# A change to a kernel

A Trainium2 kernel in raw Bass. Each change is traced through the code before it is run; then its result is given, and at the end why.

## The inputs

From the reference program:

~~~python
D_MODEL = 1024
BATCH = 1
SEQ = 256
DEPTH = 1
GLA_HEADS = 4
GLA_DK = 64
GLA_DV = 128
GLA_GATE_RANK = 16
GLA_GATE_TEMP = 16.0
GLA_CHUNK = 64
SWA_HEADS = 8
SWA_KV_HEADS = 2
SWA_HEAD_DIM = 64
SWA_WINDOW = 128
SWA_BLOCK = 128
PEER_HEADS = 8
PEER_N_KEYS = 128
PEER_N_EXPERTS = PEER_N_KEYS * PEER_N_KEYS
PEER_QUERY_DIM = 256
PEER_TOPK = 16
PEER_TOKEN_BLOCK = 128
RMS_EPS = 1e-6
GLA_QK_WIDTH = GLA_HEADS * GLA_DK
GLA_WIDTH = GLA_HEADS * GLA_DV
SWA_WIDTH = SWA_HEADS * SWA_HEAD_DIM
SWA_KV_WIDTH = SWA_KV_HEADS * SWA_HEAD_DIM
MIX_WIDTH = GLA_WIDTH + SWA_WIDTH
IN_WIDTH = 2 * GLA_QK_WIDTH + GLA_WIDTH + GLA_GATE_RANK + GLA_WIDTH + SWA_WIDTH + 2 * SWA_KV_WIDTH
DEPTH_2 = 2
N_HEADS = 8
HEAD_DIM = D_MODEL // N_HEADS
Q_LORA = 256
KV_LORA = 128
IDX_HEADS = 8
IDX_DIM = 64
IDX_TOPK_MAX = 256
N_KV_GROUPS = 2
HEADS_PER_GROUP = N_HEADS // N_KV_GROUPS
CMP_LEN = 32
CMP_STRIDE = 16
CMP_HID = 256
SLC_BLK = 64
N_SLC_MAX = 16
WIN = 512
D_FF = 4 * D_MODEL
Q_BLK = 128
def setup_inputs(seed=0):
    out = dict(first_inputs(seed))
    for name, value in second_inputs(seed + 1).items():
        if name != "x":
            out[name + "_2"] = value
    return out
def setup_inputs(seed=0):
    import zlib
    import numpy as np
    out = dict(_drawn_inputs(seed))
    spreads = {}
    factors = {'norm2_g': 3.291,
     'b_gla_alpha': 2.944,
     'gla_norm_g': 3.818,
     'swa_norm_g': 3.269,
     'g_attn_2': 2.708,
     'g_mlp_2': 15.709,
     'a_g_q_lat_2': 3.11,
     'a_g_kv_lat_2': 8.0,
     'a_g_k_idx_2': 3.164,
     'g_kv_shared_2': 200.0,
     'cmp_pos_k_2': 28.37,
     'g_final_2': 175.449,
     'cmp_pos_v_2': 64.0}
    for name, (base, spread) in spreads.items():
        noise = np.random.default_rng([zlib.crc32(name.encode()), seed]).standard_normal(out[name].shape)
        drawn = base * np.exp(spread * noise) if base else spread * noise
        out[name] = __import__('jax').numpy.asarray(drawn.astype(out[name].dtype))
    for name, factor in factors.items():
        out[name] = (out[name] * factor).astype(out[name].dtype)
    return out
~~~

## The kernel

This version passes the check below. Parts that the changes do not touch are left out, as marked.

~~~python
from contextlib import ExitStack
import concourse.bass as bass
from concourse import mybir
ALU = mybir.AluOpType
ACT = mybir.ActivationFunctionType
F32 = mybir.dt.float32
BF16 = mybir.dt.bfloat16
F32R = mybir.dt.float32r
U32 = mybir.dt.uint32
I32 = mybir.dt.int32
AX = mybir.AxisListType.X
P = 128
T = 256
TT = T // P
D = 1024
# ... lines 16 to 19 left out
GH, GK, GV, CHUNK, SUB = 4, 64, 128, 64, 16
# ... lines 21 to 24 left out
SH, SD = 8, 64
PH, NKEY, TOPK = 8, 128, 16
NH, HD = 8, 128
IH, IDIM, ITOP = 8, 64, 64
QL = 256
NB = 32
CL, CS, NCMP = 32, 16, 15
HID = 256
FF = 4096
BROW = 384
_COUNTS = [("w_in", 18), ("w_out", 8), ("peer_q", 16), ("peer_u", 128),
           ("peer_v", 128), ("a_in", 4), ("uq", 2), ("q_idx", 1), ("uk", 1), ("uv", 1), ("a_o", 8), ("mlp0", 64),
           ("kv", 8), ("kv_t", 4), ("w1k", 8), ("w1v", 8), ("w2", 1), ("b_in", 8), ("b_o", 8), ("mlp1", 64)]
SLOT, _n = {}, 0
for _name, _k in _COUNTS:
    SLOT[_name] = _n
    _n += _k
# ... lines 42 to 47 stand in the diff
for _name, _k in _USES:
    USE[_name] = _n
    _n += _k
SPLIT, _n = {}, 0
for _name, _k in _COUNTS:
    if _name in ("w_out", "peer_q", "peer_u", "peer_v", "a_o", "mlp0", "kv", "b_in", "b_o", "mlp1"):
        SPLIT[_name] = _n
        _n += _k
XSPLIT = {n: i for i, n in enumerate(["w_out", "peer", "a_o", "mlp0", "kv", "b_in", "b_o", "mlp1"])}
KV_TILES = (0, 1, 2, 3, 4, 5, 8, 9, 6, 7, 10, 11)
BODY = 8
_COLS = [("b_ada", 48), ("n1", 8), ("n2", 8), ("b_alpha", 2), ("gla_g", 4), ("swa_g", 4), ("fin", 8),
         ("attn", 16), ("mlp", 16), ("q_lat", 2), ("kv_lat", 1), ("k_idx", 1), ("kv_sh", 8), ("fin2", 8),
         ("pos_k", 32), ("pos_v", 32)]
COL, _n = {}, 0
for _name, _k in _COLS:
    COL[_name] = _n
# ... lines 65 to 75 left out
        for k in ("swa", "dsa", "nsa")}
OUTNO = []
for _u in UNITS:
    OUTNO.append((OUTNO[-1] if OUTNO else -1) + (1 if _u[4] else 0))
SEMS = """inputs_loaded consts_made casts_made c_silu ada_used chain_dve chain_act chain_pool slots_used evacs alr_psum
alr_copied z_psum squares sums roots normed la_parts ex_ready ex_done gla_ops kl_psum kl_copied gla_scores
# ... lines 82 to 88 stand in the diff
cmp_t_copied out_ready out_stored""".split()
def build(nc, xT_d, c_d, cols_d, ada_d, weights_d, small_d, alpha_d, keys_d, relb_d, onehot_d, sinks_d, out_d):
    ctx = ExitStack()
    with ctx:
        place = {"next": -(-nc.sbuf_base // 64) * 64}
        def sb(name, shape, dt=F32, offset=None):
            size = {F32: 4, F32R: 4, BF16: 2}[dt]
            for k in shape[1:]:
                size *= k
            assert offset is not None or place["next"] + size <= nc.sbuf_usable_end
            if offset is None:
                offset = place["next"]
                place["next"] += -(-size // 64) * 64
            where[name] = offset
            return nc.alloc_sbuf_tensor_at(name, shape, dt, offset=offset)
        where = {}
# ... lines 105 to 109 left out
        ring_hi = sb("ring_hi", [P, 2, D], F32R)
        big = sb("big", [P, NKEY, T])
        XT = sb("XT", [P, C, T])
        Xh, Xl = sb("Xh", [P, C, T], F32R), sb("Xl", [P, C, T], F32R)
        scr = sb("scr", [P, 2 * D])
        sq = sb("sq", [P, C, T])
        R = sb("R", [P, 3 * T])
        tk = sb("tk", [P, 2304])
        ones = sb("ones", [P, P])
        ident = sb("ident", [P, P])
        iota = sb("iota", [P, P])
        zeros = sb("zeros", [P, T], BF16)
        cols = sb("cols", [P, NCOL])
# ... lines 123 to 129 stand in the diff
        at = {"front": 0, "back": 0}
        def area(part, *dims):
            n = 1
            for d in dims:
                n *= d
            v = bigf[:, at[part]:at[part] + n]
            at[part] += -(-n // 16) * 16
            assert at[part] <= NKEY * T
            if len(dims) == 2:
                v = v.rearrange("p (a b) -> p a b", b=dims[1])
            elif len(dims) == 3:
                v = v.rearrange("p (a b c) -> p a b c", b=dims[1], c=dims[2])
# ... lines 142 to 159 stand in the diff
        qg, kg = area("front", HP, T), area("front", HP, T)
        rs = area("front", GH, T)
        qs, ks = area("front", 4, T), area("front", T)
        vg, vs = area("front", TT, GH, P), area("front", TT, P)
        zb, zab, zln, la = (area("front", HP, T) for _ in range(4))
        B = area("front", HP, T)
# ... lines 166 to 193 left out
        KV = area("back", 12, T)
# ... lines 195 to 209 left out
        HTb = area("back", C, T)
        act_h, act_l = area_r("act_h", 4, T), area_r("act_l", 4, T)
        pacc = ctx.enter_context(nc.psum_tensor("pacc", [P, C, T], F32))
        paccf = pacc[:, :, :].rearrange("p a b -> p (a b)")
# ... lines 214 to 219 stand in the diff
        def column(name, i=0):
            return cols[:, COL[name] + i:COL[name] + i + 1]
        def strided(view, dims):
            a = view.ap
            return bass.AP(tensor=view.tensor, offset=view.offset, ap=[list(a[0])] + [list(d) for d in dims])
        def spread(keys):
            a = keys.ap
            return bass.AP(tensor=keys.tensor, offset=keys.offset, ap=[list(a[0]), [1, 4], [0, P]])
        def score_psum(u):
# ... lines 229 to 234 stand in the diff
            return paccf[rows, (1024, 0)[w % 2]:(1024, 0)[w % 2] + P]
        def keys_of(u):
            return P if UNITS[u][1] == 0 else T
        def tick(g, per_round, base):
            return base if g is None else g * per_round + base
        halves = (slice(0, 512), slice(512, D))
        def split_high(act, name, k, g=None):
            n = SLOT[name] + k
            act.wait_ge(slot_full[n % RING], tick(g, BODY // RING * 16, 16 * (n // RING + 1)))
            act.wait_ge(s["slots_used"], tick(g, BODY, n - 1))
            for half in halves:
                nc.scalar.activation(ring_hi[:, n % 2, half], ring[:, n % RING, half], ACT.Copy).then_inc(s["split_hi"], 1)
        def split_low(eng, api, name, k, g=None):
            n = SLOT[name] + k
            for j, half in enumerate(halves):
                eng.wait_ge(s["split_hi"], tick(g, 2 * BODY, 2 * (SPLIT[name] + k) + j + 1))
                api.tensor_tensor(ring_lo[:, n % RING, half], ring[:, n % RING, half],
                                  ring_hi[:, n % 2, half], ALU.subtract).then_inc(s["split_lo"], 1)
        block = ctx.enter_context(nc.Block())
        @block.sync
        def _(sp):
            for k in range(RING):
                sp.dma_start(ring[:, k, :], weights_d[k, :, :]).then_inc(slot_full[k], 16)
            with sp.Fori(1, NSLOT // RING) as g:
                for k in range(RING):
                    sp.wait_ge(s["slots_used"], g * RING + (k + 1 - RING))
                    sp.dma_start(ring[:, k, :], weights_d[bass.ds(g * RING + k, 1), :, :].rearrange("a p n -> (a p) n"))\
                        .then_inc(slot_full[k], 16)
            sp.wait_ge(s["out_ready"], 1)
            sp.dma_start(out_d, sq[:, :, :].rearrange("p a b -> p (a b)")).then_inc(s["out_stored"], 16)
            sp.wait_ge(s["out_stored"], 16)
        @block.gpsimd
        def _(pool):
            n = [0]
            def step(ins):
                n[0] += 1
                ins.then_inc(s["chain_pool"], 1)
                pool.wait_ge(s["chain_pool"], n[0])
# ... lines 273 to 288 left out
            nc.gpsimd.affine_select(out=ndist, in_=ndist, compare_op=ALU.is_ge, fill=NEG, base=-1,
                                    pattern=[[1, T]], channel_multiplier=-1).then_inc(s["consts_made"], 1)
            with pool.Fori(1, MOD // ARING) as g:
                for k in range(ARING):
# ... lines 293 to 320 stand in the diff
                src = bass.AP(tensor=row_dram.tensor, offset=h * P * BROW + P - 1, ap=[[BROW - 1, P], [1, T]])
                pool.dma_start(Bt[:, h, :], src).then_inc(s["bias_loaded"], 16)
            pool.dma_start(small, small_d[:, :, 16:48]).then_inc(s["bias_loaded"], 16)
            step(nc.gpsimd.memset(cmask, 1.0))
# ... lines 325 to 344 left out
        def _(pe):
            mm = nc.tensor.matmul
            def wait_slot(n):
                pe.wait_ge(slot_full[n % RING], 16 * (n // RING + 1))
            def project(n, e, rhs):
                wait_slot(n)
                if e >= 2:
                    pe.wait_ge(s["evacs"], e - 1)
# ... lines 353 to 355 left out
                last.then_inc(s["slots_used"], 1)
            def project_tokens(n, e, lhs):
                wait_slot(n)
                pe.wait_ge(s["evacs"], e - 1)
# ... lines 360 to 363 left out
                last.then_inc(s["slots_used"], 1)
            def norm_sum(k, chunks=C):
                pe.wait_ge(s["squares"], k)
                for c in range(chunks):
                    last = mm(pn[:, 0:T], ones[:, :], sq[:, c, :], start=(c == 0), stop=(c == chunks - 1))
                last.then_inc(s["sums"], 1)
            def split_ready(name, k, half, g):
                pe.wait_ge(s["split_lo"], tick(g, 2 * BODY, 2 * (SPLIT[name] + k) + half + 1))
            def three(out, n, w, xh, xl, start, stop):
                mm(out, ring_hi[:, n % 2, w], xh, start=start, stop=False, skip_group_check=True)
                mm(out, ring_hi[:, n % 2, w], xl, start=False, stop=False, skip_group_check=True)
                return mm(out, ring_lo[:, n % RING, w], xh, start=False, stop=stop, skip_group_check=True)
            def up_slot(name, k, e, g, per_round, x=None):
                n = SLOT[name] + k
                pe.wait_ge(s["evacs"], tick(g, per_round, e - 1))
                for c in range(C):
                    if c % 4 == 0:
                        split_ready(name, k, c // 4, g)
                        if x is not None:
                            pe.wait_ge(s["x_split"], 2 * XSPLIT[x] + c // 4 + 1)
                    last = three(entry(e), n, slice(c * P, (c + 1) * P), Xh[:, c, :], Xl[:, c, :], c == 0, c == C - 1)
                last.then_inc(s["slots_used"], 1)
            def down_slot(name, k, xh, xl, g):
                n = SLOT[name] + k
                for m in range(C):
                    if m % 4 == 0:
                        split_ready(name, k, m // 4, g)
                    last = three(pacc[:, m, :], n, slice(m * P, (m + 1) * P), xh, xl, False, False)
                last.then_inc(s["slots_used"], 1)
            def attend(kind, query, keys, values, extra=None):
# ... lines 394 to 408 left out
                def products(u):
# ... lines 410 to 497 left out
            mm(pn[:, :], ones[:, :], sq[:, 2:4, :], start=True, stop=True).then_inc(s["sums"], 1)
# ... lines 499 to 516 left out
            def key_scores(i):
                pe.wait_ge(s["evacs"], USE["peer_q"] + i + 1)
                if i >= 4:
                    pe.wait_ge(s["peer_copied"], i - 3)
                for tt in range(TT):
                    last = mm(paccf[:, i % 4 * 512 + tt * P:i % 4 * 512 + (tt + 1) * P], sq[:, i % 4, tt * P:(tt + 1) * P],
                              keysT[:, (i % 2) * P:(i % 2 + 1) * P], start=True, stop=True)
                last.then_inc(s["peer_scored"], 1)
            for i in range(2 * PH):
                up_slot("peer_q", i, USE["peer_q"] + i, None, 0, "peer" if i == 0 else None)
# ... lines 527 to 533 stand in the diff
            for tt in range(TT):
                for q in range(3):
# ... lines 536 to 555 stand in the diff
                              skip_group_check=True)
                return last
            def close_acc():
                for b in range(2 * 4):
# ... lines 560 to 571 stand in the diff
            pe.wait_ge(s["normed"], NORM["attn0"])
            for i in range(4):
                project(SLOT["a_in"] + i, USE["a_in"] + i, HTb)
            pe.wait_ge(s["bias_loaded"], 16 * (NH + 1))
            for tt in range(TT):
# ... lines 577 to 579 left out
            last.then_inc(s["widx_psum"], 1)
# ... lines 581 to 584 left out
            mm(pm[:, :], ones[:, :], sq[:, 2:4, :], start=True, stop=True).then_inc(s["sums"], 1)
            pe.wait_ge(s["normed"], NORM["lat"])
            for i in range(2):
# ... lines 588 to 593 left out
                last.then_inc(s["slots_used"], 1)
            n, e = SLOT["q_idx"], USE["q_idx"]
            wait_slot(n)
            pe.wait_ge(s["evacs"], e)
# ... lines 598 to 601 left out
            last.then_inc(s["slots_used"], 1)
# ... lines 603 to 610 left out
            last.then_inc(s["slots_used"], 1)
            pe.wait_ge(s["evacs"], e + 2)
# ... lines 613 to 629 left out
            last.then_inc(s["slots_used"], 1)
            for i in range(C):
                up_slot("a_o", i, USE["a_o"] + i, None, 0, "a_o" if i == 0 else None)
            def mlp(name):
# ... lines 634 to 637 left out
                pe.wait_ge(s["x_split"], 2 * XSPLIT[name] + 2)
# ... lines 639 to 653 left out
            for kv in range(2):
                for i in range(8):
# ... lines 656 to 660 left out
                    last.then_inc(s["slots_used"], 1)
# ... lines 662 to 677 left out
            last.then_inc(s["slots_used"], 1)
# ... lines 679 to 713 left out
        def _(act):
            n = [0]
            def step(ins):
                n[0] += 1
                ins.then_inc(s["chain_act"], 1)
                act.wait_ge(s["chain_act"], n[0])
            def f(out, in_, func, **k):
                return nc.scalar.activation(out, in_, func, **k)
# ... lines 722 to 734 left out
            def attend(kind, out_of):
# ... lines 736 to 750 left out
                def outs(u):
                    if UNITS[u][5]:
                        rows, dst = out_of(u)
# ... lines 754 to 764 left out
            for dst, src in ((cs, c_d.partition_broadcast(P)), (XT[:, :, :], xT_d), (cols[:, :], cols_d), (walr, small_d[:, :, 0:16]),
                             (walpha[0:16, :], alpha_d), (keysT, keys_d), (relb[0:NB, :], relb_d),
                             (oneh[0:NB, :], onehot_d), (sinks[:, :], sinks_d.partition_broadcast(P))):
                act.dma_start(dst, src).then_inc(s["inputs_loaded"], 16)
# ... lines 769 to 772 left out
            for h in range(NH):
                act.wait_ge(s["row_psum"], h + 1)
                f(brow[:, h, :], (pm, pn)[h % 2][:, 0:BROW], ACT.Copy).then_inc(s["row_copied"], 1)
# ... lines 776 to 779 left out
            f(alr[0:16, :], pm[0:16, 0:T], ACT.Copy).then_inc(s["alr_copied"], 1)
# ... lines 781 to 787 left out
            for i in range(18):
                e = USE["w_in"] + i
                src = entry(e)
# ... lines 791 to 811 left out
            f(kp, kp, ACT.Exp, scale=inv).then_inc(s["ex_done"], 1)
            act.wait_ge(s["kl_psum"], 1)
            f(klT, paccf[:, 512:1024].rearrange("p (a b c) -> p a b c", a=HP, b=TT), ACT.Copy).then_inc(s["kl_copied"], 1)
            act.wait_ge(s["intra_psum"], 1)
            for par in range(2):
                dst = og.rearrange("p h (a b t) -> p h a b t", a=2, b=2)[:, :, :, par, :]
# ... lines 818 to 824 left out
            f(Rg[:, 512:1024], pn[:, :], ACT.Sqrt, scale=1.0 / GV, bias=eps[:, 0:1]).then_inc(s["roots"], 1)
# ... lines 826 to 841 left out
            act.wait_ge(s["x_ready"], 1)
# ... lines 843 to 847 left out
            def scores_copy(i):
                act.wait_ge(s["peer_scored"], i + 1)
                if i >= 4:
                    act.wait_ge(s["peer_read"], i - 3)
                f(scr[:, i % 4 * T:(i % 4 + 1) * T], paccf[:, i % 4 * 512:i % 4 * 512 + T], ACT.Copy)\
                    .then_inc(s["peer_copied"], 1)
            for i in range(2 * PH):
# ... lines 855 to 858 left out
                evac(SLOT["peer_q"] + i, sq[:, i % 4, :], entry(USE["peer_q"] + i))
                if i >= 2:
                    scores_copy(i - 2)
            scores_copy(2 * PH - 2)
# ... lines 863 to 882 stand in the diff
            Rl = R[:, 0:768].rearrange("p (q t) -> p q t", q=3)
            for tt in range(TT):
# ... lines 885 to 904 stand in the diff
            act.wait_ge(s["x_ready"], 3)
            squares(XT[:, :, :], sq[:, :, :])
            root(NORM["attn0"])
            for i in range(4):
                evac(SLOT["a_in"] + i, (cq[:, 0, :], cq[:, 1, :], ckv, ki)[i], entry(USE["a_in"] + i))
            act.wait_ge(s["evacs"], USE["a_in"] + 4)
# ... lines 911 to 913 left out
            act.wait_ge(s["widx_psum"], 1)
            f(wi, pm[:, 0:TT * IH].rearrange("p (a b) -> p a b", a=TT), ACT.Copy,
              scale=float(IH) ** -0.5 * float(IDIM) ** -0.5).then_inc(s["widx_copied"], 1)
            act.wait_ge(s["sums"], NORM["lat"])
            f(R[:, 0:T], pn[:, 0:T], ACT.Sqrt, scale=1.0 / QL, bias=eps[:, 0:1])
            f(R[:, T:3 * T], pm[:, :], ACT.Sqrt, scale=1.0 / P, bias=eps[:, 0:1]).then_inc(s["roots"], 1)
            for i in range(2):
                act.wait_ge(s["slots_used"], SLOT["uq"] + i + 1)
                last = f(qT[:, 4 * i:4 * i + 4, :], pacc[:, 4 * i:4 * i + 4, :], ACT.Copy)
            last.then_inc(s["q_copied"], 1)
            act.wait_ge(s["slots_used"], SLOT["q_idx"] + 1)
            for j in range(2):
                f(qi[:, 2 * j:2 * j + 2, :], pu[:, (USE["q_idx"] + j) % 2, :].rearrange("p (a b) -> p a b", a=2), ACT.Copy)\
                    .then_inc(s["evacs"], 1)
            act.wait_ge(s["ckv_psum"], 1)
            f(ckvT, pn[:, 0:T].rearrange("p (a b) -> p a b", a=TT), ACT.Copy).then_inc(s["ckv_copied"], 1)
            act.wait_ge(s["slots_used"], SLOT["uk"] + 1)
            f(qa, pacc[:, :, :], ACT.Copy, scale=float(HD) ** -0.5).then_inc(s["qabs_copied"], 1)
# ... lines 932 to 939 left out
            act.wait_ge(s["slots_used"], SLOT["uv"] + 1)
# ... lines 941 to 943 left out
            def mlp(name, x_no, tiles):
                act.wait_ge(s["x_ready"], x_no)
# ... lines 946 to 949 left out
                def hidden_tile(k, g=None):
                    j, done = k % 4, (k // BODY) * 4 + k % 4
                    act.wait_ge(s["slots_used"], tick(g, BODY, SLOT[name] + k + 1))
                    f(relu_t[:, j, :], entry(USE[name] + j), ACT.Relu).then_inc(s["evacs"], 1)
                    act.wait_ge(s["evacs"], tick(g, 4, USE[name] + done + 1))
                    f(act_t[:, j, :], relu_t[:, j, :], ACT.Square).then_inc(s["act_f32"], 1)
                    act.wait_ge(s["act_f32"], tick(g, 4, tiles + done + 1))
                    f(act_h[:, j, :], act_t[:, j, :], ACT.Copy).then_inc(s["act_hi"], 1)
# ... lines 958 to 971 left out
            act.wait_ge(s["x_ready"], 5)
# ... lines 973 to 983 left out
            for kv in range(2):
                act.wait_ge(s["slots_used"], SLOT[("w1k", "w1v")[kv]] + 8)
                f(hgelu[0:2 * NCMP, kv, :], (pm, pn)[kv][0:2 * NCMP, 0:HID], ACT.Gelu_apprx_tanh).then_inc(s["hid_gelu"], 1)
            act.wait_ge(s["hid_psum"], 1)
            f(hid.rearrange("p a b c -> p (a b) c"),
              paccf[:, 0:P].rearrange("p (a c) -> p a c", c=32)[:, :, 0:2 * NCMP], ACT.Copy).then_inc(s["hid_copied"], 1)
            act.wait_ge(s["slots_used"], SLOT["w2"] + 1)
            f(kc, pm[:, 64:64 + 2 * NCMP], ACT.Copy).then_inc(s["kc_copied"], 1)
# ... lines 992 to 998 left out
            f(gates, pm[:, 0:TT * 24].rearrange("p (a b) -> p a b", a=TT), ACT.Exp, scale=-1.0).then_inc(s["gate_exp"], 1)
# ... lines 1000 to 1002 left out
            f(pcT, pm[:, 0:T].rearrange("p (a b) -> p a b", a=TT), ACT.Copy).then_inc(s["cmp_t_copied"], 1)
# ... lines 1004 to 1015 left out
        def _(dve):
            v = nc.vector
            n = [0]
            def step(ins):
                n[0] += 1
                ins.then_inc(s["chain_dve"], 1)
                dve.wait_ge(s["chain_dve"], n[0])
# ... lines 1023 to 1120 left out
            for par in range(2):
                dst = pm_sb.rearrange("p (a b) c d -> p a b c d", b=2)[:, :, par, :, :]
# ... lines 1123 to 1141 left out
            for par in range(2):
                src = paccf[:, 512 + par * 512:1024 + par * 512].rearrange("p (a t) -> p a t", a=2)[:, :, CHUNK:T]
                dst = ogh[:, :, par, CHUNK:T]
# ... lines 1145 to 1153 left out
            v.tensor_tensor(og, og, rs, ALU.mult).then_inc(s["gla_done"], 1)
# ... lines 1155 to 1169 left out
            v.tensor_copy(stats[:, 0:1], stats[:, 0:1]).then_inc(s["normed"], 1)
            x_low("w_out", os_, 1)
            def residual(name, gate=None):
                for i in range(C):
# ... lines 1174 to 1176 left out
                    dve.wait_ge(s["slots_used"], SLOT[name] + i + 1)
                    if gate is None:
                        v.tensor_tensor(XT[:, i, :], entry(e), XT[:, i, :], ALU.add).then_inc(s["evacs"], 1)
                    else:
                        v.scalar_tensor_tensor(XT[:, i, :], entry(e), gate(i), XT[:, i, :], ALU.mult, ALU.add)\
                            .then_inc(s["evacs"], 1)
                dve.wait_ge(s["evacs"], USE[name] + C)
                v.tensor_copy(stats[:, 0:1], stats[:, 0:1]).then_inc(s["x_ready"], 1)
# ... lines 1185 to 1194 left out
            lists = tk[:, 1536:2304].rearrange("p (q a c) -> p q a c", q=3, a=TT)
            sqf = sq[:, :, :].rearrange("p a b -> p (a b)")
# ... lines 1197 to 1210 left out
            for i in range(2 * PH):
                h, half = i // 2, i % 2
                dve.wait_ge(s["peer_copied"], i + 1)
                best16([(scr[:, i % 4 * T + tt * P:i % 4 * T + (tt + 1) * P], vv[:, tt, half, h, :], iu[:, tt, half, h, :],
                         sqf[:, 1024 + tt * P:1024 + (tt + 1) * P]) for tt in range(TT)]).then_inc(s["peer_read"], 1)
                dve.wait_ge(s["peer_read"], i + 1)
            step(v.tensor_copy(tk[:, 512:1024], tk[:, 512:1024].bitcast(U32)))
            cand = scr[:, :]
            for tt in range(TT):
                a = strided(tk[:, tt * 256:tt * 256 + 1], [[16, PH], [1, 16], [0, 16]])
                b = strided(tk[:, tt * 256 + 128:tt * 256 + 129], [[16, PH], [0, 16], [1, 16]])
                step(v.tensor_tensor(cand.rearrange("p (a b c) -> p a b c", a=PH, b=16), a, b, ALU.add))
                step(best16([(cand[:, h * 256:(h + 1) * 256], gs[:, tt, h, :], ci[:, tt, h, :],
                              sqf[:, h * 256:(h + 1) * 256]) for h in range(PH)]))
            cif = tk[:, 1280:1536].bitcast(U32)
# ... lines 1226 to 1241 stand in the diff
            v.tensor_tensor(g3, g3, strided(mx[:, 0:1], [[1, 16], [0, 16]]), ALU.subtract).then_inc(s["gate_logits"], 1)
            dve.wait_ge(s["gates_exp"], 1)
            step(v.tensor_reduce(mx, g3, AX, ALU.add))
            step(v.reciprocal(mx, mx))
# ... lines 1246 to 1284 stand in the diff
                                              ALU.mult, ALU.add)
            last.then_inc(s["x_ready"], 1)
            dve.wait_ge(s["x_ready"], 2)
            scaled(XT, XT, [column("fin", c) for c in range(C)], NORM["fin"]).then_inc(s["x_ready"], 1)
            dve.wait_ge(s["x_ready"], 3)
            v.tensor_copy(stats[:, 0:1], stats[:, 0:1]).then_inc(s["normed"], 1)
# ... lines 1291 to 1299 left out
            for i in range(TT * IH):
# ... lines 1301 to 1303 left out
                if i % IH:
                    dve.wait_ge(s["rel_added"], i)
                    v.scalar_tensor_tensor(score[:, tt, 0:L], rel[:, i % 4, 0:L], wi[:, tt, h:h + 1], score[:, tt, 0:L],
                                           ALU.mult, ALU.add).then_inc(s["rel_added"], 1)
# ... lines 1308 to 1311 left out
            for r in range(ITOP // 8):
                for tt in range(TT):
                    L = (tt + 1) * P
                    src = score if r == 0 else work
                    last = v.max(top8[:, tt, :], src[:, tt, 0:L])
                step(last)
                for tt in range(TT):
                    L = (tt + 1) * P
                    src = score if r == 0 else work
# ... lines 1321 to 1327 left out
            def dsa_bias(u, S, ps):
# ... lines 1329 to 1331 left out
                v.tensor_tensor(S, S, selb[:, tt, 0:L], ALU.add).then_inc(s["att_biased"], 1)
# ... lines 1333 to 1337 left out
            def mlp_out(name, k):
# ... lines 1339 to 1341 left out
                def hidden_low(k, g=None):
                    done = (k // BODY) * 4 + k % 4 + (0 if name == "mlp0" else FF // P)
                    dve.wait_ge(s["act_hi"], tick(g, 4, done + 1))
# ... lines 1345 to 1359 left out
                dve.wait_ge(s["acc_done"], k)
                v.tensor_tensor(XT[:, :, :], pacc[:, :, :], XT[:, :, :], ALU.add).then_inc(s["x_ready"], 1)
                dve.wait_ge(s["x_ready"], 5 if name == "mlp0" else 7)
            mlp_out("mlp0", 2)
            step(scaled(HS, XT, [column("kv_sh", c) for c in range(C)], NORM["attn1"]))
            v.tensor_copy(stats[:, 0:1], stats[:, 0:1]).then_inc(s["hs_ready"], 1)
# ... lines 1366 to 1374 left out
            dve.wait_ge(s["evacs"], USE["kv"] + 4)
            for kv in range(2):
                for g in range(2):
                    src = strided(KV[:, 2 * kv + g, 0:1], [[1, CL], [CS, NCMP]])
# ... lines 1379 to 1384 left out
            for j in range(2):
                for g in range(2):
                    src = strided(hid[:, 1, j, g * NCMP:g * NCMP + 1], [[0, 4], [1, NCMP]])
# ... lines 1388 to 1434 left out
def kernel(**inputs):
# ... lines 1436 to 1446 left out
    w_out = a["w_out"][0]
    w_out = np.concatenate([w_out[:512], w_out[512:].reshape(SH, SD, D)[pair].reshape(512, D)])
# ... lines 1449 to 1502 left out
~~~

## The check

Each version is built for the chip and then run in the instruction-level simulator with its race detector on. The run must end, and the outputs must be finite and agree with the reference within bounds. A version can fail by a data race, a semaphore race, a deadlock, NaN or inf, wrong values, a read of memory that it has not written, or a refusal by the build. The simulator fills memory that was never written with NaN and refuses most reads of bytes that still belong to an earlier tile. The race detector takes semaphore waits and drains, with what follows from them, as order. Queue order serves between TensorE's matmuls and transposes, except in the row-tile case below; on another engine it does not order a compute instruction's write after an earlier compute instruction's read, whatever the distance. It also counts as data races, when nothing orders them, two engines on one PSUM bank and 32-partition quadrant, reads included; two matmuls from different row tiles of one tiling mode into one bank and quadrant; and two Pool instructions in which different Q7 cores both read or both write the same 16 partitions, the cores being counted from each operand's start partition. A wait on an engine's compute instruction covers its earlier compute instructions. Most reads of SBUF or PSUM bytes last written under another tensor's name are refused, padding included.

## Change 1, to the kernel above

~~~diff
--- before.py
+++ after.py
@@ -42,6 +42,8 @@
 NSLOT = _n
 MOD = 6 * C
 ARING = 4
+GATED_FROM = 40
+GROUPS = T // 4
 _USES = [("w_in", 18), ("w_out", 8), ("peer_q", 16), ("peer_u", 128), ("a_in", 4), ("q_idx", 2), ("a_o", 8),
          ("mlp0", 32), ("kv", 12), ("b_in", 8), ("b_o", 8), ("mlp1", 32)]
 USE, _n = {}, 0
@@ -82,7 +84,7 @@
 gla_scores_masked state_psum states_ready intra_psum inter_psum intra_copied gla_o_ready gla_done att_scored
 att_biased att_max att_exp att_normed att_transposed att_copied att_pv att_out peer_scored peer_copied
 peer_read split_hi split_lo x_hi x_split slice_hi slice_lo act_f32 act_hi gate_logits gates_exp lists_ready
-lists_psum lists_copied first_keys onehot_a onehot_b gated products combined acc_done x_ready widx_psum
+lists_psum lists_copied ones_set onehots products combined weighted acc_done x_ready widx_psum
 widx_copied rel_psum rel_relu rel_added causal_done relb_spread row_psum row_copied row_stored bias_loaded
 bias_ready q_copied qabs_copied ckv_psum ckv_copied act_tiles hs_ready windows_ready hid_gelu hid_psum
 hid_copied hid_spread kc_copied vc_ready gate_psum gate_exp cmp_psum cmp_shifted cmp_exp cmp_ready cmp_t
@@ -123,7 +125,6 @@
         mod = sb("mod", [P, 48])
         gain = sb("gain", [P, 2 * C])
         eps = sb("eps", [P, 1])
-        first = sb("first", [P, 16])
         stats = sb("stats", [P, 16])
         sinks = sb("sinks", [P, SH])
         bigf = big[:, :, :].rearrange("p a b -> p (a b)")
@@ -142,18 +143,20 @@
             elif len(dims) == 4:
                 v = v.rearrange("p (a b c d) -> p a b c d", b=dims[1], c=dims[2], d=dims[3])
             return v
+        vh = sb("vh", [P, 2, T], F32R, where["sq"])
+        vl = sb("vl", [P, 2, T], F32R, where["sq"] + 2 * T * 4)
         def area_r(name, *dims):
             n = dims[0] * dims[1]
             offset = where["big"] + 4 * at["back"]
             at["back"] += n
             return sb(name, [P, *dims], F32R, offset)[:, :, :]
         HTf = area("front", C, T)
+        keysT = area("front", 2 * P)
         brow = area("front", NH, BROW)
         early = brow.rearrange("p a b -> p (a b)")
         Rg, Psw = early[:, 0:D], early[:, D:D + 4 * 288].rearrange("p (a b) -> p a b", b=288)
         aring = area("front", ARING, D)
         cs = area("front", D)
-        keysT = area("front", 2 * P)
         walr = area("front", C, 16)
         walpha = area("front", 256)
         alr = area("front", T)
@@ -214,6 +217,7 @@
         pu = ctx.enter_context(nc.psum_tensor("pu", [P, 2, 512], F32))
         pm = ctx.enter_context(nc.psum_tensor("pm", [P, 512], F32))
         pn = ctx.enter_context(nc.psum_tensor("pn", [P, 512], F32))
+        iota_ps = paccf[:, 3 * 512:3 * 512 + P]
         row_dram = nc.dram_tensor("bias_row", (NH, P, BROW), F32, kind="Internal").ap()
         def slot(n):
             return ring[:, n % RING, :]
@@ -229,6 +233,8 @@
             return (pm[:, 0:T], pn[:, 0:T], pu[:, 0, 0:T], pu[:, 1, 0:T])[u % 4]
         def entry(e):
             return pu[:, e % 2, 0:T]
+        def slab_psum(k):
+            return (paccf[:, 0:T], paccf[:, 1024:1024 + T])[k % 2] if k < GATED_FROM + GROUPS else (pm, pn)[k % 2][:, 0:T]
         def turned_psum(u):
             return paccf[:, (512, 1536)[u % 2]:(512, 1536)[u % 2] + T]
         def out_psum(w, rows):
@@ -293,28 +299,14 @@
                     pool.wait_ge(s["ada_used"], g * ARING + (k + 1 - ARING))
                     pool.dma_start(aring[:, k, :], ada_d[bass.ds(g * ARING + k, 1), :, :].rearrange("a p n -> (a p) n"))\
                         .then_inc(ada_full[k], 16)
+            pool.wait_ge(s["x_split"], 2 * XSPLIT["w_out"] + 2)
+            nc.gpsimd.memset(big[:, GATED_FROM:NKEY, :], 1.0).then_inc(s["ones_set"], 1)
             pool.wait_ge(s["slots_used"], SLOT["peer_q"])
             for i in range(2 * PH):
                 split_low(pool, nc.gpsimd, "peer_q", i)
             with pool.Fori(0, NKEY // BODY) as g:
                 for k in range(BODY):
                     split_low(pool, nc.gpsimd, "peer_u", k, g)
-            pool.wait_ge(s["lists_copied"], 1)
-            nc.gpsimd.tensor_copy(first[:, 4:8], R[:, 4:8]).then_inc(s["first_keys"], 1)
-            nc.gpsimd.memset(first[:, 0:4], 0.0).then_inc(s["onehot_a"], 1)
-            with pool.Fori(0, T // 16) as g:
-                for q in (1, 3):
-                    pool.wait_ge(s["products"], g * 4 + q)
-                    pool.wait_ge(s["first_keys"], g * 2 + (q + 1) // 2)
-                    pool.wait_ge(s["onehot_a"], g * 2 + (q + 1) // 2)
-                    nxt = (q + 2) % 4
-                    nc.gpsimd.tensor_copy(first[:, 4 * nxt:4 * nxt + 4], R[:, bass.ds(g * 16 + (q + 2) * 4, 4)])\
-                        .then_inc(s["first_keys"], 1)
-                    for k in range(4):
-                        j = q * 4 + k
-                        last = nc.gpsimd.tensor_scalar(sq[:, j // 2, j % 2 * P:(j % 2 + 1) * P], iota[:, :],
-                                                       first[:, j:j + 1], None, ALU.is_equal)
-                    last.then_inc(s["onehot_a"], 1)
             pool.wait_ge(s["x_ready"], 2)
             pool.wait_ge(s["row_stored"], 16)
             for h in range(NH):
@@ -527,7 +519,7 @@
                 if i >= 1:
                     key_scores(i - 1)
             key_scores(2 * PH - 1)
-            with pe.Fori(0, NKEY // BODY) as g:
+            with pe.Fori(0, GATED_FROM // BODY) as g:
                 for k in range(BODY):
                     up_slot("peer_u", k, USE["peer_u"] + k, g, BODY)
             pe.wait_ge(s["lists_ready"], 1)
@@ -536,20 +528,20 @@
                     bank = (pm, pn)[tt]
                     last = nc.tensor.transpose(bank[:, q * P:(q + 1) * P], tk[:, 1536 + (q * TT + tt) * P:
                                                1536 + (q * TT + tt + 1) * P], ident[:, :])
-                    if tt == 1 and q < 2:
-                        last.then_inc(s["products"], 1)
             last.then_inc(s["lists_psum"], 1)
-            with pe.Fori(0, T // 16) as g:
-                for q in range(4):
-                    if q % 2:
-                        pe.wait_ge(s["onehot_a"], g * 2 + (q + 3) // 2)
-                    pe.wait_ge(s["gated"], g * 4 + (q + 1))
-                    pe.wait_ge(s["combined"], g * 4 + (q + 1))
-                    for k in range(4):
-                        j = q * 4 + k
-                        last = mm((pm, pn)[q % 2][:, k * P:(k + 1) * P], sq[:, j // 2, j % 2 * P:(j % 2 + 1) * P],
+            with pe.Fori(GATED_FROM // BODY, (GATED_FROM + GROUPS) // BODY) as g:
+                for k in range(BODY):
+                    up_slot("peer_u", k, USE["peer_u"] + k, g, BODY)
+                    pe.wait_ge(s["onehots"], tick(g, BODY, k - GATED_FROM + 1))
+                    pe.wait_ge(s["combined"], tick(g, BODY, k - GATED_FROM + 1))
+                    for i in range(4):
+                        j = k % 4 * 4 + i
+                        last = mm((pm, pn)[k % 2][:, i * P:(i + 1) * P], sq[:, j // 2, j % 2 * P:(j % 2 + 1) * P],
                                   scr[:, j * P:(j + 1) * P], start=True, stop=True)
                     last.then_inc(s["products"], 1)
+            with pe.Fori((GATED_FROM + GROUPS) // BODY, NKEY // BODY) as g:
+                for k in range(BODY):
+                    up_slot("peer_u", k, USE["peer_u"] + k, g, BODY)
             def open_acc():
                 for b in range(2 * 4):
                     last = mm(paccf[:, b * T:(b + 1) * T], zeros[:, 0:P], zeros[:, :], start=(b % 2 == 0), stop=False,
@@ -560,12 +552,13 @@
                     last = mm(paccf[:, b * T:(b + 1) * T], zeros[:, 0:P], zeros[:, :], start=False, stop=True,
                               skip_group_check=True)
                 last.then_inc(s["acc_done"], 1)
-            pe.wait_ge(s["combined"], T // 4 + 2)
+            pe.wait_ge(s["combined"], GROUPS + 2)
+            pe.wait_ge(s["weighted"], GROUPS + 2)
             open_acc()
             with pe.Fori(0, NKEY // BODY) as g:
                 for k in range(BODY):
                     pe.wait_ge(s["slice_lo"], g * BODY + (k + 1))
-                    down_slot("peer_v", k, Xh[:, k % 2, :], Xl[:, k % 2, :], g)
+                    down_slot("peer_v", k, vh[:, k % 2, :], vl[:, k % 2, :], g)
             close_acc()
             norm_sum(NORM["fin"])
             norm_sum(NORM["attn0"])
@@ -863,20 +856,22 @@
             scores_copy(2 * PH - 1)
             act.wait_ge(s["row_stored"], 16)
             def expert_tile(k, g=None):
-                n = SLOT["peer_u"] + k
-                act.wait_ge(s["slots_used"], tick(g, BODY, n + 1))
+                act.wait_ge(s["slots_used"], tick(g, BODY, SLOT["peer_u"] + k + 1))
                 dst = big[:, k, :] if g is None else big[:, bass.ds(g * BODY + k, 1), :]
                 f(dst, entry(USE["peer_u"] + k), ACT.Gelu).then_inc(s["evacs"], 1)
+            def gated_tile(k, place, g=None):
+                act.wait_ge(s["slots_used"], tick(g, BODY, SLOT["peer_u"] + k + 1))
+                act.wait_ge(s["weighted"], tick(g, BODY, k - GATED_FROM + 1))
+                f(place, entry(USE["peer_u"] + k), ACT.Gelu).then_inc(s["evacs"], 1)
+            def value_slice(k, g=None):
+                src = big[:, k, :] if g is None else big[:, bass.ds(g * BODY + k, 1), :]
+                f(vh[:, k % 2, :], src, ACT.Copy).then_inc(s["slice_hi"], 1)
             split_high(act, "peer_u", 0)
             split_high(act, "peer_u", 1)
-            with act.Fori(0, NKEY // BODY - 1) as g:
+            with act.Fori(0, GATED_FROM // BODY) as g:
                 for k in range(BODY):
                     split_high(act, "peer_u", k + 2, g)
                     expert_tile(k, g)
-            for k in range(NKEY - BODY, NKEY):
-                if k + 2 < NKEY:
-                    split_high(act, "peer_u", k + 2)
-                expert_tile(k)
             act.wait_ge(s["gate_logits"], 1)
             f(tk[:, 1024:1280], tk[:, 1024:1280], ACT.Exp).then_inc(s["gates_exp"], 1)
             act.wait_ge(s["lists_psum"], 1)
@@ -885,20 +880,26 @@
                 last = f(Rl[:, :, tt * P:(tt + 1) * P],
                          (pm, pn)[tt][:, 0:3 * P].rearrange("p (q t) -> p q t", q=3), ACT.Copy)
             last.then_inc(s["lists_copied"], 1)
-            act.wait_ge(s["lists_copied"], 1)
-            with act.Fori(0, T // 16) as g:
-                for q in range(4):
-                    act.wait_ge(s["onehot_b"], g * 4 + (q + 1))
-                    for k in range(4):
-                        j = q * 4 + k
-                        last = f(scr[:, j * P:(j + 1) * P], scr[:, j * P:(j + 1) * P], ACT.Copy,
-                                 scale=R[:, bass.ds(g * 16 + (j + 2 * T), 1)])
-                    last.then_inc(s["gated"], 1)
-            act.wait_ge(s["combined"], T // 4 + 2)
-            with act.Fori(0, NKEY // BODY) as g:
+            with act.Fori(GATED_FROM // BODY, (GATED_FROM + GROUPS) // BODY) as g:
                 for k in range(BODY):
-                    split_high(act, "peer_v", k, g)
-                    f(Xh[:, k % 2, :], big[:, bass.ds(g * BODY + k, 1), :], ACT.Copy).then_inc(s["slice_hi"], 1)
+                    split_high(act, "peer_u", k + 2, g)
+                    gated_tile(k, slab_psum(k), g)
+            act.wait_ge(s["combined"], GROUPS + 2)
+            for k in range(GATED_FROM + GROUPS, NKEY):
+                if k + 2 < NKEY:
+                    split_high(act, "peer_u", k + 2)
+                else:
+                    value_slice(k + 2 - NKEY)
+                    split_high(act, "peer_v", k + 2 - NKEY)
+                gated_tile(k, slab_psum(k))
+            act.wait_ge(s["weighted"], NKEY - GATED_FROM + 2)
+            with act.Fori(0, NKEY // BODY - 1) as g:
+                for k in range(BODY):
+                    split_high(act, "peer_v", k + 2, g)
+                    value_slice(k + 2, g)
+            for k in range(NKEY - BODY, NKEY - 2):
+                split_high(act, "peer_v", k + 2)
+                value_slice(k + 2)
             act.wait_ge(s["x_ready"], 2)
             squares(XT[:, :, :], sq[:, :, :])
             root(NORM["fin"])
@@ -1226,16 +1227,20 @@
             step(v.tensor_scalar(tk[:, 0:256].bitcast(U32), cif, 4, None, ALU.logical_shift_right))
             step(v.tensor_scalar(tk[:, 256:512].bitcast(U32), cif, 15, None, ALU.bitwise_and))
             step(v.tensor_copy(tk[:, 0:512], tk[:, 0:512].bitcast(U32)))
+            step(v.tensor_copy(iota_ps, iota[:, :]))
             for q in range(2):
                 for tt in range(TT):
-                    oh = sqf.rearrange("p (a b) -> p a b", b=16)
-                    p_b = strided(tk[:, q * 256 + tt * P:q * 256 + tt * P + 1], [[1, P], [0, 16]])
-                    it = strided(iota[:, 0:1], [[0, P], [1, 16]])
-                    step(v.tensor_tensor(oh, p_b, it, ALU.is_equal))
-                    key = strided(tk[:, 512 + tt * 256 + q * 128:513 + tt * 256 + q * 128], [[16, PH], [0, 16], [1, 16]])
-                    oh4 = sqf.rearrange("p (a b c) -> p a b c", a=PH, b=16)
-                    step(v.tensor_tensor(oh4, oh4, key, ALU.mult))
-                    step(v.tensor_reduce(lists[:, q, tt, :], oh, AX, ALU.add))
+                    for h in range(0, PH, 4):
+                        oh = paccf[:, 0:1024].rearrange("p (a b) -> p a b", b=16)
+                        r0 = q * 256 + tt * P + h * 16
+                        p_b = strided(tk[:, r0:r0 + 1], [[1, 64], [0, 16]])
+                        it = strided(iota_ps[:, 0:1], [[0, 64], [1, 16]])
+                        step(v.tensor_tensor(oh, p_b, it, ALU.is_equal))
+                        k0 = 512 + tt * 256 + q * 128 + h * 16
+                        key = strided(tk[:, k0:k0 + 1], [[16, 4], [0, 16], [1, 16]])
+                        oh4 = paccf[:, 0:1024].rearrange("p (a b c) -> p a b c", a=4, b=16)
+                        step(v.tensor_tensor(oh4, oh4, key, ALU.mult))
+                        step(v.tensor_reduce(lists[:, q, tt, h * 16:(h + 4) * 16], oh, AX, ALU.add))
             g3 = tk[:, 1024:1280].rearrange("p (a b) -> p a b", b=16)
             mx = scr[:, 0:16]
             step(v.tensor_copy(mx, strided(tk[:, 1024:1025], [[16, TT * PH]])))
@@ -1246,39 +1251,67 @@
             v.tensor_tensor(lists[:, 2, :, :].rearrange("p a (h k) -> p (a h) k", k=16), g3,
                             strided(mx[:, 0:1], [[1, 16], [0, 16]]), ALU.mult).then_inc(s["lists_ready"], 1)
             dve.wait_ge(s["lists_copied"], 1)
-            def onehot_b(q, g=None):
-                if q % 2 == 0:
-                    keys = R[:, q * 4:q * 4 + 4] if g is None else R[:, bass.ds(g * 16 + q * 4, 4)]
-                    v.tensor_tensor(sq[:, q % 4 * 2:q % 4 * 2 + 2, :].rearrange("p a (b n) -> p (a b) n", b=2),
-                                    strided(iota[:, 0:1], [[0, 4], [1, P]]), spread(keys), ALU.is_equal)
-                r0 = T + q * 4
-                keys = R[:, r0:r0 + 4] if g is None else R[:, bass.ds(g * 16 + r0, 4)]
-                dst = scr[:, q % 4 * 512:(q % 4 + 1) * 512].rearrange("p (a b) -> p a b", a=4)
-                v.tensor_tensor(dst, strided(iota[:, 0:1], [[0, 4], [1, P]]), spread(keys), ALU.is_equal)\
-                    .then_inc(s["onehot_b"], 1)
-            def combine(q, g=None):
-                dve.wait_ge(s["products"], tick(g, 4, q + 3))
-                w = (big[:, :, q * 4:q * 4 + 4] if g is None else big[:, :, bass.ds(g * 16 + q * 4, 4)])
-                w = w.rearrange("p e t -> p t e")
-                v.tensor_tensor(w, (pm, pn)[q % 2][:, :].rearrange("p (t e) -> p t e", t=4), w, ALU.mult)\
+            def listed(q, j, g, n=4):
+                r0 = q * T + 4 * j
+                return R[:, r0:r0 + n] if g is None else R[:, bass.ds(g * 4 * BODY + (r0 - 4 * GATED_FROM), n)]
+            def first_keys(j, g=None):
+                v.tensor_tensor(sq[:, j % 4 * 2:j % 4 * 2 + 2, :].rearrange("p a (b n) -> p (a b) n", b=2),
+                                strided(iota_ps[:, 0:1], [[0, 4], [1, P]]), spread(listed(0, j, g)), ALU.is_equal)
+            def second_keys(j, g=None):
+                for i in range(4):
+                    last = v.tensor_scalar(scr[:, (j % 4 * 4 + i) * P:(j % 4 * 4 + i + 1) * P], iota_ps,
+                                           listed(1, j, g, 4)[:, i:i + 1], listed(2, j, g, 4)[:, i:i + 1],
+                                           ALU.is_equal, ALU.mult)
+                last.then_inc(s["onehots"], 1)
+            def combine(j, g=None):
+                dve.wait_ge(s["products"], tick(g, BODY, j + 1 - (GATED_FROM if g is not None else 0)))
+                w = big[:, :, j * 4:j * 4 + 4] if g is None else big[:, :, bass.ds(g * 4 * BODY + (4 * j - 4 * GATED_FROM), 4)]
+                dve.wait_ge(s["weighted"], tick(g, BODY, j + 2 - (GATED_FROM if g is not None else 0)))
+                v.tensor_tensor(w, (pm, pn)[j % 2][:, :].rearrange("p (t e) -> p e t", t=4), w, ALU.mult)\
                     .then_inc(s["combined"], 1)
+            def weigh(k, place, g=None):
+                dve.wait_ge(s["evacs"], tick(g, BODY, USE["peer_u"] + k + 1))
+                w = big[:, k, :] if g is None else big[:, bass.ds(g * BODY + k, 1), :].rearrange("p a b -> p (a b)")
+                v.tensor_tensor(w, place, w, ALU.mult).then_inc(s["weighted"], 1)
+            def slice_low(k, g=None):
+                dve.wait_ge(s["slice_hi"], tick(g, BODY, k + 1))
+                src = big[:, k, :] if g is None else big[:, bass.ds(g * BODY + k, 1), :].rearrange("p a b -> p (a b)")
+                v.tensor_tensor(vl[:, k % 2, :], src, vh[:, k % 2, :], ALU.subtract).then_inc(s["slice_lo"], 1)
             v.tensor_copy(stats[:, 0:1], stats[:, 0:1]).then_inc(s["combined"], 2)
-            onehot_b(0)
-            onehot_b(1)
-            with dve.Fori(0, T // 16 - 1) as g:
-                for q in range(4):
-                    onehot_b(q + 2, g)
-                    combine(q, g)
-            for q in range(T // 4 - 4, T // 4):
-                if q + 2 < T // 4:
-                    onehot_b(q + 2)
-                combine(q)
-            with dve.Fori(0, NKEY // BODY) as g:
+            v.tensor_copy(stats[:, 0:1], stats[:, 0:1]).then_inc(s["weighted"], 2)
+            dve.wait_ge(s["ones_set"], 1)
+            first_keys(0)
+            second_keys(0)
+            first_keys(1)
+            second_keys(1)
+            with dve.Fori(GATED_FROM // BODY, (GATED_FROM + GROUPS) // BODY - 1) as g:
                 for k in range(BODY):
-                    split_low(dve, v, "peer_v", k, g)
-                    dve.wait_ge(s["slice_hi"], g * BODY + (k + 1))
-                    v.tensor_tensor(Xl[:, k % 2, :], big[:, bass.ds(g * BODY + k, 1), :].rearrange("p a b -> p (a b)"),
-                                    Xh[:, k % 2, :], ALU.subtract).then_inc(s["slice_lo"], 1)
+                    combine(k, g)
+                    first_keys(k + 2, g)
+                    dve.wait_ge(s["combined"], tick(g, BODY, k - GATED_FROM + 3))
+                    weigh(k, slab_psum(k), g)
+                    second_keys(k + 2, g)
+            for j in range(GROUPS - BODY, GROUPS):
+                combine(j)
+                if j + 2 < GROUPS:
+                    first_keys(j + 2)
+                dve.wait_ge(s["combined"], j + 3)
+                weigh(GATED_FROM + j, slab_psum(GATED_FROM + j))
+                if j + 2 < GROUPS:
+                    second_keys(j + 2)
+            for k in range(GATED_FROM + GROUPS, NKEY):
+                if k + 2 >= NKEY:
+                    slice_low(k + 2 - NKEY)
+                    split_low(dve, v, "peer_v", k + 2 - NKEY)
+                weigh(k, slab_psum(k))
+            dve.wait_ge(s["weighted"], NKEY - GATED_FROM + 2)
+            with dve.Fori(0, NKEY // BODY - 1) as g:
+                for k in range(BODY):
+                    split_low(dve, v, "peer_v", k + 2, g)
+                    slice_low(k + 2, g)
+            for k in range(NKEY - BODY, NKEY - 2):
+                split_low(dve, v, "peer_v", k + 2)
+                slice_low(k + 2)
             dve.wait_ge(s["acc_done"], 1)
             for i in range(C):
                 last = v.scalar_tensor_tensor(XT[:, i, :], pacc[:, i, :], mod[:, 40 + i:41 + i], XT[:, i, :],
~~~

### Trace

1. Hunks in order.
- Constants: GATED_FROM=40, GROUPS=64.
- Semaphores: first_keys, onehot_a, onehot_b and gated go. ones_set, onehots and weighted come.
- SBUF: `first` goes. `vh`/`vl` alias `sq` (bytes 0-2047 and 2048-4095). `keysT` moves up behind HTf.
- PSUM: `iota_ps` is pacc bank 3. `slab_psum` is bank 0 or 2 below tile 104, then pm/pn.
- Pool: memset of big[40:128] to 1.0; its one-hot loop is removed.
- PE: peer_u split into tiles 0-39, 40-103 (with a product group each) and 104-127. peer_v reads vh/vl.
- ACT: gated tiles go into PSUM slabs; the slices and high halves of peer_v slots 0 and 1 move into steps 126 and 127.
- DVE: list building in pacc banks 0-1; new first_keys, second_keys, combine, weigh and slice_low; the low halves of peer_v 0 and 1 also move into steps 126 and 127.

2. Moved keysT. HTf takes words 0-2047, so keysT is words 2048-2303. The memset starts at word 40*256=10240 and does not touch it. The tiles over it are written after `key_scores(15)`, since peer_u follows on PE. Some area definitions are left out, so later overlap of this range cannot be decided here.

3. Memset. It waits `x_split` >= 2, the low halves of w_out. DVE waits `ones_set` before its first combine. Readers of the old attention data precede the split by the printed order; the remaining lines are left out.

4. Operand legality. The Trainium skill's PSUM page allows at most one PSUM tensor input to a VectorE instruction. `is_equal` takes tk and iota_ps; the product takes oh4 and key; combine takes pm/pn and big; weigh takes place and big. In second_keys the scalars are pointers in SBUF. Each has one PSUM tensor, and all outputs in PSUM are fp32. Legal.

5. Group counts. `combined` and `weighted` both start with +2.
- Group 0 (g=5, k=0): PE waits onehots 40+0-40+1=1 and combined 1. DVE combine(0) waits products 1 and weighted 2. weigh waits combined 3. gated_tile(40) waits weighted 1.
- Group 2: PE waits combined 3, which is combine(0), so pm is free. gated_tile(42) waits weighted 3, which is weigh(40), so bank 0 is free.
- The last loop trip g=11, k=7 gives combine 55, keys up to 57. The tail runs 56-63, with keys added up to 63.
- Column index: g*32+4k-160 is 0 at g=5, k=0. R index r0-160+g*32 is r0 itself at g=5.
The counts close.

6. Does the product order matter for values? Tile 40+j gets its gelu by weigh and each token group its gate by combine. Both multiply a base of 1.0, and the cross waits (weighted j+2, combined j+3) serialise the overlapping writes. Tiles 0-39 hold gelu already. Layout `p (t e) -> p e t` matches big's [e, t]. No fault.

7. One-hot buffers. first_keys(k+2) writes sq chunks (k+2)%4*2, last read by product k-2. combine(k) has waited products k+1. Safe, and the same holds for scr.

8. Banks. ACT writes bank 0 while DVE reads bank 2 or 3, and the same bank passes over through evacs/weighted. Tile 104 goes to pm after ACT waits combined 66, so pm is free of products. `open_acc` waits weighted 66, which is tile 103, the last slab in pacc. Clean.

9. vh/vl. ACT writes vh[0] at step 126, after combined 66, which implies products 64, so PE has finished with sq. vl[0] is written by DVE after the same. vh[k%2] for slice k+2 is written after split_high(k+2), which waits slots_used covering slot k. Both halves are written under the new name before PE reads them. Closed.

10. Now the early peer_v splits. Could the shared counter `split_lo` mix producers? SPLIT: w_out 0-7, peer_q 8-23, peer_u 24-151, peer_v from 152. Pool runs `split_low(pool, nc.gpsimd, "peer_u", k, g)` and DVE runs `split_low(dve, v, "peer_v", ...)`; both do `.then_inc(s["split_lo"], 1)`.
PE's wait for peer_u tile 127 is 2*151+1=303, then 304. Those are meant to be Pool's increments. peer_v slot 0 is meant to give 305 and 306.

11. What holds DVE's first increment back? At step 126 DVE does slice_low(0) (slice_hi 1), then split_low(peer_v 0), waiting split_hi 305. ACT gives 305 after `act.wait_ge(s["slots_used"], n - 1)` with n=170, so 169: tile 126 used. That needed split_lo only at 302.
Pool's low half of tile 127 needs just split_hi 303 and 304, issued by ACT at step 125. Nothing makes ACT or DVE follow Pool's two instructions: weigh(125) waits only evacs of tile 125, and tile 127 has not been needed by anyone yet.

12. Does another line order it? ACT's slot 0 wait is 169, not 170; only peer_v slot 1 waits slots_used 170 (tile 127 used). In step 126 there is no wait on split_lo in DVE or ACT. A legal order is therefore: PE finishes tile 126 at split_lo=302; ACT splits peer_v 0; DVE increments to 303 while Pool has not finished ring_lo for tile 127. PE's wait at 303 is met by DVE's increment and it would read an unfinished ring_lo.
The old code had ACT evacuate all 128 tiles first, so PE had consumed every Pool increment. On peer_q the printed line `pool.wait_ge(s["slots_used"], SLOT["peer_q"])` gives that same handover between engines; here none remains.

13. Liveness. Step 126's ACT wait on 169 needs PE up_slot 126, which needs evacs of tile 124 and split_lo 302, all available. Step 127's wait on 170 needs evacs of 125, done. DVE waits split_hi for peer_v 0 before weigh(126), while ACT's gated_tile(126) waits only weighted 87 (tile 124). No cycle.

14. Ranking. No earlier certain fault appears in the printed lines. The increment of `split_lo` by DVE for peer_v slot 0 is unordered with Pool's last peer_u increments and with PE's waits at 303/304. In ordinary timing Pool may well be ahead and the numbers right, but the race detector judges by order. The same hazard would also show as a race on ring_lo, yet it arises through the semaphore. The forecast is a semaphore race.

Verdict before the run: it fails with a semaphore race (chance of passing: 12 in 100).

### Result

The version failed with a data race.

~~~text
RaceCondition: Single-core race (core 0)
READ(stats_68) without proper synchronization with prior op WRITE(stats_68) which is DVE instruction #566, but this READ is only synchronized with DVE instructions through #565.
Prior Instruction I-7943 : DVE TensorCopy out=[dt.float32@stats_68_set:[[16, 128], [1, 1]]] in=[dt.float32@stats_68_set:[[16, 128], [1, 1]]]  update:S[combined]+=2
Current Instruction I-7944 : DVE TensorCopy out=[dt.float32@stats_68_set:[[16, 128], [1, 1]]] in=[dt.float32@stats_68_set:[[16, 128], [1, 1]]]  update:S[weighted]+=2
~~~

## Trying a fix

The message sets current I-7944, whose update is weighted+=2, against prior I-7943, combined+=2. Both are DVE copies of stats[:, 0:1] onto itself. The added second copy reads what the first, DVE instruction #566, writes; DVE is known finished only through #565, since no wait stands between the copies and queue order does not cover that read. The repair tried here waits for combined to reach 2, the first copy's own increment, before the second copy. No other printed pair of bare stats copies is adjacent. A separate missing wait, found in steps 11 and 12, is mended too: DVE's peer_v increments of split_lo need Pool's 2 * SPLIT["peer_v"] = 304 first. Waiting there keeps the early split and does not hold back earlier weigh calls.

~~~diff
--- before.py
+++ after.py
@@ -1279,4 +1279,5 @@
                 v.tensor_tensor(vl[:, k % 2, :], src, vh[:, k % 2, :], ALU.subtract).then_inc(s["slice_lo"], 1)
             v.tensor_copy(stats[:, 0:1], stats[:, 0:1]).then_inc(s["combined"], 2)
+            dve.wait_ge(s["combined"], 2)
             v.tensor_copy(stats[:, 0:1], stats[:, 0:1]).then_inc(s["weighted"], 2)
             dve.wait_ge(s["ones_set"], 1)
@@ -1303,4 +1304,5 @@
                 if k + 2 >= NKEY:
                     slice_low(k + 2 - NKEY)
+                    dve.wait_ge(s["split_lo"], 2 * SPLIT["peer_v"])
                     split_low(dve, v, "peer_v", k + 2 - NKEY)
                 weigh(k, slab_psum(k))
~~~

The first wait completes the stats write before the second copy reads it. The second puts DVE's increments 305 to 308 after Pool's 304. Pool reaches 304 from split_hi 304, which ACT issues in step 125 without needing weigh(126), so no cycle forms. The counts of combined and weighted stay unchanged. The remaining risk is a conflict in left-out users of the moved areas or of the memory set to 1.0. Chance of passing: 72 in 100.

The patched version passed the check.

The check confirms that the added order suffices; the patched version was not run on a chip. The patch cures the reported pair, and the change keeps its structure. It gives up one overlap: DVE's low half of `peer_v` slot 0, and `weigh(126)` behind it, can no longer pass Pool's last `peer_u` split. No run tested the wait on `split_lo` alone, so its need rests on the code.

## Why change 1 failed

The deciding rule is the check's: on VectorE a read after a write by the same engine needs a wait that covers the write or an explicit drain between them, and the Trainium skill's Vector engine page says that the DRAIN after every DVE op does not make it safe. Before the change the `combined` copy stood alone behind its wait, with no `stats` reader beside it.

On a chip the first copy writes back the value it read, so a stale and a fresh read of column 0 are equal. By the code, this pair changes no number, and only the checker objects.

The trace in hindsight. The forecast was right that the version fails, but wrong about the kind of fault and its place. Step 5 noted "`combined` and `weighted` both start with +2" and took the two copies for counter arithmetic. It did not look at their operand, `stats[:, 0:1]`, which is both input and output of both. Step 14's "No earlier certain fault appears" is therefore false.

The race of steps 10 to 12 recounts correctly: ACT's wait for 169 covers tile 126 but not tile 127, so DVE could supply 303 before Pool. For a wait for at least a count that increments of 1 make up, an uncounted increment of 1 is safe only when it is ordered after that wait or after the increments it counted. Here it was ordered after neither. The data race was reported first, so no run showed this one. The patched version closes it by making DVE wait for 304, the last count that Pool supplies for `peer_u`, before it starts on `peer_v`.

To carry over. When a change adds a dummy VectorE copy only to raise a semaphore, check its operand bytes against every earlier instruction that no wait yet covers. To pass this race detector, two such self-copies on one column need a wait or an explicit drain that orders the second after the first, or separate columns.
